# A change to a kernel

A Trainium2 kernel in Tile. Each change is traced through the code before it is run; then its result is given, and at the end why.

## The inputs

From the reference program:

~~~python
D_MODEL = 1024
BATCH = 1
SEQ = 1024
DEPTH = 2
D_MIX = 2 * D_MODEL
W_POOL = D_MIX // 4
W_FFT = D_MIX // 4
W_SSD = D_MIX // 4
W_ATTN = D_MIX - W_POOL - W_FFT - W_SSD
POOL_WINDOWS = (2, 4, 8, 16)
POOL_GC = W_POOL // len(POOL_WINDOWS)
SSD_HEAD_DIM = 64
SSD_HEADS = W_SSD // SSD_HEAD_DIM
SSD_GROUPS = 2
SSD_STATE = 128
CONV_K = 4
CONV_LEFT = 2
CONV_CH = W_SSD + 2 * SSD_GROUPS * SSD_STATE
CHUNK = 128
HEAD_DIM = 64
N_Q_HEADS = W_ATTN // HEAD_DIM
N_KV_HEADS = 2
Q_PER_KV = N_Q_HEADS // N_KV_HEADS
KV_W = N_KV_HEADS * HEAD_DIM
ROPE_AXIS_DIM = HEAD_DIM // 2
ROPE_THETA = 10000.0
GRID_W = 64
BLOCK_Q = CHUNK
N_META = 16
META_PAD = (-N_META) % CHUNK
NORM_EPS = 1e-6
SPLIT_SIZES = (W_POOL, W_POOL, W_FFT, W_FFT, CONV_CH, W_SSD, 2 * SSD_HEADS, W_ATTN, KV_W, KV_W, W_ATTN)
IN_COLS = sum(SPLIT_SIZES)
kernel_name = "hybrid_pool_fourier_ssd_gqa_encoder"
_drawn_inputs = setup_inputs
def setup_inputs(seed: int = 0) -> dict:
    key = jax.random.key(seed)
    ks = jax.random.split(key, 16)
    f32 = jnp.float32
    nrm = lambda k, shape, s: jax.random.normal(k, shape, f32) * s
    x = nrm(ks[0], (BATCH, SEQ, D_MODEL), 1.0)
    meta_tokens = nrm(ks[1], (N_META, D_MODEL), 1.0)
    norm_w = 1.0 + nrm(ks[2], (DEPTH, D_MODEL), 0.02)
    w_in = nrm(ks[3], (DEPTH, D_MODEL, IN_COLS), D_MODEL ** -0.5)
    w_out = nrm(ks[4], (DEPTH, D_MIX, D_MODEL), D_MIX ** -0.5)
    pool_w = nrm(ks[5], (DEPTH, len(POOL_WINDOWS), POOL_GC, POOL_GC), POOL_GC ** -0.5)
    pool_scale = 1.0 + nrm(ks[6], (DEPTH, W_POOL), 0.02)
    fourier_w = nrm(ks[7], (DEPTH, W_FFT, W_FFT), W_FFT ** -0.5)
    conv_w = nrm(ks[8], (DEPTH, CONV_K, CONV_CH), CONV_K ** -0.5)
    conv_b = nrm(ks[9], (DEPTH, CONV_CH), 0.02)
    dt0 = jnp.exp(jax.random.uniform(ks[10], (DEPTH, 2, SSD_HEADS), f32, np.log(1e-3), np.log(1e-1)))
    dt_bias = dt0 + jnp.log(-jnp.expm1(-dt0))
    a_log = jnp.log(jax.random.uniform(ks[11], (DEPTH, 2, SSD_HEADS), f32, 1.0, 16.0))
    d_skip = 1.0 + nrm(ks[12], (DEPTH, SSD_HEADS), 0.1)
    ssd_norm_w = 1.0 + nrm(ks[13], (DEPTH, W_SSD), 0.02)
    q_norm_w = 1.0 + nrm(ks[14], (DEPTH, HEAD_DIM), 0.02)
    k_norm_w = 1.0 + nrm(ks[15], (DEPTH, HEAD_DIM), 0.02)
    return {"x": x, "meta_tokens": meta_tokens, "norm_w": norm_w, "w_in": w_in, "w_out": w_out,
            "pool_w": pool_w, "pool_scale": pool_scale, "fourier_w": fourier_w,
            "conv_w": conv_w, "conv_b": conv_b, "dt_bias": dt_bias, "a_log": a_log,
            "d_skip": d_skip, "ssd_norm_w": ssd_norm_w, "q_norm_w": q_norm_w, "k_norm_w": k_norm_w}
def setup_inputs(seed=0):
    import zlib
    import numpy as np
    out = dict(_drawn_inputs(seed))
    spreads = {}
    factors = {'pool_scale': 8.0, 'conv_b': 2.744, 'ssd_norm_w': 4.53, 'q_norm_w': 8.0, 'k_norm_w': 8.0}
    for name, (base, spread) in spreads.items():
        noise = np.random.default_rng([zlib.crc32(name.encode()), seed]).standard_normal(out[name].shape)
        drawn = base * np.exp(spread * noise) if base else spread * noise
        out[name] = __import__('jax').numpy.asarray(drawn.astype(out[name].dtype))
    for name, factor in factors.items():
        out[name] = (out[name] * factor).astype(out[name].dtype)
    return out
~~~

## The kernel

This version passes the check below. Parts that the changes do not touch are left out, as marked.

~~~python
from contextlib import ExitStack
from itertools import islice
import numpy as np
import concourse.bass as bass
import concourse.tile as tile
from concourse import mybir
from concourse._compat import with_exitstack
F32 = mybir.dt.float32
F32R = mybir.dt.float32r
AF = mybir.ActivationFunctionType
ALU = mybir.AluOpType
AX = mybir.AxisListType
PSUM = bass.MemoryType.PSUM
# ... lines 14 to 16 left out
NM = 16
L = NM + SEQ
DEPTH = 2
EPS = 1e-6
CH = [(0, 348), (348, 346), (694, 346)]
SLOT = 1056
QC = 104
NQ = L // QC
# ... lines 25 to 28 left out
T_UP, T_GP, T_FA, T_FB, T_GF, T_XBC, T_Z, T_Q, T_K, T_V, T_GA = 0, 4, 8, 10, 12, 16, 24, 28, 32, 33, 34
NT = 38
V_NW, V_PS, V_CW, V_CB, V_SN, V_DS, V_QN, V_KN, V_DTB, V_AL = 0, 8, 12, 44, 52, 56, 60, 61, 62, 63
# ... lines 32 to 36 left out
def hybrid_trunk(ctx: ExitStack, tc: tile.TileContext, io, out, depth=DEPTH, taps=None):
    nc = tc.nc
    taps = taps or {}
    def tap(name, ap, idx=None):
        if name in taps:
            nc.sync.dma_start(taps[name] if idx is None else taps[name][idx], ap)
    const = ctx.enter_context(tc.tile_pool(name="const", bufs=1))
    bigp = ctx.enter_context(tc.tile_pool(name="bigp", bufs=1))
    wp = ctx.enter_context(tc.tile_pool(name="wp", bufs=2))
    smp = ctx.enter_context(tc.tile_pool(name="smp", bufs=2))
    psp = ctx.enter_context(tc.tile_pool(name="psp", bufs=2, space=PSUM))
    drp = ctx.enter_context(tc.tile_pool(name="drp", bufs=1, space=DRAM))
    ct = const.tile([128, NC], F32, name="ct")
    nc.sync.dma_start(ct, io["consts"])
    vecs = const.tile([128, DEPTH * NV], F32, name="vecs")
    nc.sync.dma_start(vecs, io["vecs"])
    ident = ct[:, C_ID:C_ID + 128]
    blk = ct[:, C_BLK:C_BLK + 128]
    ones = const.tile([128, 128], F32, name="ones")
    nc.vector.memset(ones, 1.0)
    epst = const.tile([128, 1], F32, name="epst")
    nc.vector.memset(epst, EPS)
    NBIG = 33
    uid = [0]
    def nm(s):
        uid[0] += 1
# ... lines 63 to 74 stand in the diff
        nc.scalar.copy(hi, src)
        nc.vector.tensor_tensor(lo, src, f(hi), op=ALU.subtract)
    def mm3(out_ps, ah, al, bh, bl, start, stop):
        nc.tensor.matmul(out_ps, ah, bh, start=start, stop=False)
        nc.tensor.matmul(out_ps, ah, bl, start=False, stop=False)
        nc.tensor.matmul(out_ps, al, bh, start=False, stop=stop)
    def rstd(ssum, cw, n, tag="n"):
        lt = sm(tag)
        nc.scalar.activation(lt[:, :cw], ssum, AF.Ln, bias=epst, scale=1.0 / n)
        y = sm(tag)
        nc.scalar.activation(y[:, :cw], lt[:, :cw], AF.Exp, scale=-0.5)
        u = sm(tag)
        nc.scalar.activation(u[:, :cw], y[:, :cw], AF.Square)
        nc.vector.scalar_tensor_tensor(u[:, :cw], ssum, n * EPS, u[:, :cw], op0=ALU.add, op1=ALU.mult)
        nc.vector.tensor_scalar(u[:, :cw], u[:, :cw], -0.5 / n, 1.5, op0=ALU.mult, op1=ALU.add)
        nc.vector.tensor_tensor(y[:, :cw], y[:, :cw], u[:, :cw], op=ALU.mult)
# ... lines 91 to 93 left out
    def vec(l, col, n=1):
        return vecs[:, l * NV + col:l * NV + col + n]
    def prenorm(l, h):
        hh = [big(F32R) for _ in range(8)]
        hl = [big(F32R) for _ in range(8)]
        for c0, cw in CH:
            ss = ps("xx")
            for d in range(8):
                sq = sm()
                nc.scalar.activation(sq[:, :cw], h[d][:, c0:c0 + cw], AF.Square)
                nc.tensor.matmul(ss[:, :cw], ones, sq[:, :cw], start=(d == 0), stop=(d == 7))
            rs = rstd(ss[:, :cw], cw, D)
            for d in range(8):
                t = sm()
                nc.vector.scalar_tensor_tensor(t[:, :cw], h[d][:, c0:c0 + cw], vec(l, V_NW + d), rs[:, :cw], op0=ALU.mult, op1=ALU.mult)
                split(hh[d][:, c0:c0 + cw], hl[d][:, c0:c0 + cw], t[:, :cw])
        return hh, hl
    def wsplit(raw, kk, cols=128):
        wh = wp.tile([128, 8, 128], F32R, name=nm("wh"), tag="wh", bufs=2)
        wl = wp.tile([128, 8, 128], F32R, name=nm("wl"), tag="wl", bufs=2)
        split(wh[:, :kk, :cols], wl[:, :kk, :cols], raw)
        return wh, wl
    def wraw(src, kk, cols=128):
        w = wp.tile([128, 8, 128], F32, name=nm("wr"), tag="wr", bufs=2)
        nc.sync.dma_start(w[:, :kk, :cols], src)
        return w[:, :kk, :cols]
    def proj(s, w, evac, cols=128):
        wh, wl = w
        for ci, (c0, cw) in enumerate(CH):
            p = ps("mm")
            for k in range(8):
                mm3(p[:cols, :cw], wh[:, k, :cols], wl[:, k, :cols], s.hh[k][:, c0:c0 + cw], s.hl[k][:, c0:c0 + cw], k == 0, k == 7)
            evac(ci, c0, cw, p[:cols, :cw])
            yield
    def win(l, t):
        return wsplit(wraw(io["w1"][l, t], 8), 8)
    def proj_copy(s, w, off=0):
        t = big()
        yield from proj(s, w, lambda ci, c0, cw, p: nc.scalar.copy(t[:, off + c0:off + c0 + cw], p))
        return t
    def spill(l, s, t0, n, key):
        dst = drp.tile([n, 128, L], F32, name=nm("gd"))
        s.gd[key] = dst
        for i in range(n):
            def evac(ci, c0, cw, p):
                t = sm("s")
                nc.scalar.copy(t[:, :cw], p)
                nc.sync.dma_start(dst[i, :, c0:c0 + cw], t[:, :cw])
            yield from proj(s, win(l, t0 + i), evac)
            yield
    def gate(s, key, i):
        g = big()
        nc.sync.dma_start(g[:, :L], s.gd[key][i])
# ... lines 147 to 176 stand in the diff
        nc.vector.memset(u[:, 0:8], 0.0)
        nc.vector.memset(u[:, 8 + L:16 + L], 0.0)
        yield from proj(s, win(l, T_UP + g), lambda ci, c0, cw, p: nc.scalar.copy(u[:, 8 + c0:8 + c0 + cw], p))
        yield
        gt = gate(s, "p", g)
        yield
        pw = sm()[:, :128]
        nc.sync.dma_start(pw, io["pool_w"][l, g])
        pws = sm(dt=F32R)
        pwh, pwl = pws[:, :128], pws[:, 128:256]
        split(pwh, pwl, pw)
        cur, m = u, 1
        while m < w:
            nxt = big()
            if m == 1:
                a, b = 1, 0
                lo, n = 1, L + 15
            else:
                a, b = m // 2, -(m // 2)
# ... lines 196 to 202 stand in the diff
        if e1:
            nc.vector.tensor_tensor(cur[:, 8 + L - e1:8 + L], cur[:, 8 + L - e1:8 + L], rc[:, 12:12 + e1], op=ALU.mult)
        o = big()
# ... lines 206 to 214 stand in the diff
    def fft_tables(l, s):
        cc = big()
        nc.sync.dma_start(cc[:, :1026], io["cc"])
        t = [big() for _ in range(4)]
        cN = t[2][0:1, 512:512 + 257]
        nc.sync.dma_start(cN, io["cn"])
# ... lines 221 to 223 left out
        nc.sync.dma_start(a[0], io["fw"][l, 0])
        nc.sync.dma_start(a[1], io["fw"][l, 1])
        nc.sync.dma_start(t[2][1:128, 0:512], io["fw"][l, 2, 1:128])
        nc.sync.dma_start(a[3], io["fw"][l, 3])
        nc.sync.dma_start(wn, io["fw"][l, 2, 0:1])
# ... lines 229 to 234 left out
        for c in range(2):
            p = ps("xx")
# ... lines 237 to 240 left out
            split(o[:, 0:512], o[:, 512:1024], p)
            s.m1.append(o)
        for c in range(2):
            p = ps("xx")
# ... lines 245 to 247 left out
            split(o[:, 0:512], o[:, 512:1024], p)
            s.m2.append(o)
        p = ps("xx")
        for m in range(2):
            nc.tensor.matmul(p[0:1, :], cc[:, m * 257 + 256:m * 257 + 257], we[m], start=(m == 0), stop=False)
        nc.tensor.matmul(p[0:1, :], cN[:, 256:257], wn, start=False, stop=True)
        s.mn = big(F32R)[0:1, :1024]
        split(s.mn[:, 0:512], s.mn[:, 512:1024], p[0:1, :])
        yield
    def fft_proj(l, s):
        s.fe, s.fo = [], []
        for i in range(2):
            a = wraw(io["w1"][l, T_FA + i], 8)
            b = wraw(io["w1"][l, T_FB + i], 8)
            e_, o_ = big(), big()
            e = e_[:, :1024].rearrange("p (k c) -> p k c", c=128)
            o = o_[:, :1024].rearrange("p (k c) -> p k c", c=128)
            nc.vector.tensor_tensor(e, a, b, op=ALU.add)
            nc.vector.tensor_tensor(o, a, b, op=ALU.subtract)
            if i == 0:
                nc.vector.tensor_copy(e[:, :, 0:1], a[:, :, 0:1])
                nc.vector.tensor_copy(o[:, :, 0:1], b[:, :, 0:1])
            for kind, w in ((0, e), (1, o)):
                u = yield from proj_copy(s, wsplit(w, 8))
                fo = big()
                if kind == 0:
                    nc.vector.tensor_copy(fo[:, 0:HALF + 1], u[:, 0:HALF + 1])
                    nc.vector.tensor_tensor(fo[:, 1:HALF], u[:, 1:HALF], u[:, HALF + 1:L][:, ::-1], op=ALU.add)
                else:
                    nc.vector.memset(fo[:, 0:1], 0.0)
                    nc.vector.tensor_tensor(fo[:, 1:HALF], u[:, 1:HALF], u[:, HALF + 1:L][:, ::-1], op=ALU.subtract)
                    if i == 0:
                        y = big()[0:1, 0:HALF + 1]
                        nc.vector.tensor_copy(y, u[0:1, 0:HALF + 1])
                        nc.vector.tensor_tensor(y[:, 1:HALF], u[0:1, 1:HALF], u[0:1, HALF + 1:L][:, ::-1], op=ALU.add)
                        ny = big(F32R)
                        s.nyh, s.nyl = ny[0:1, 0:HALF + 1], ny[0:1, 528:528 + HALF + 1]
                        split(s.nyh, s.nyl, y)
                n = HALF + 1 - kind
                r = big(F32R)
                split(r[:, 0:n], r[:, 528:528 + n], fo[:, 0:n])
                (s.fe, s.fo)[kind].append(r)
                yield
    def fft_inner(l, s):
        s.uc, s.us = [], []
        for n in range(5):
            n0 = n * 128
            for kind in range(2):
                nn = min(128, HALF + 1 - kind - n0)
                src, m = ((s.fe, s.m1), (s.fo, s.m2))[kind]
                p = ps("xx")
# ... lines 299 to 306 left out
    def fft_outer(l, s):
        y = [big() for _ in range(4)]
        for ki, (k0, kw) in enumerate(KCH):
# ... lines 310 to 314 left out
            for d in range(4):
                pa, pb = ps("xx"), ps("xx")
# ... lines 317 to 330 left out
        s.fy = y
# ... lines 332 to 335 left out
    def qk_chunk(l, s, wcol, c0, cw, p):
        raw = sm("q")
# ... lines 338 to 340 left out
        ss = ps("xx")
# ... lines 342 to 353 left out
    def att_kv(l, s):
        s.k1 = [big(F32R) for _ in range(2)]
        s.k3 = [big(F32R) for _ in range(2)]
        for v in range(2):
            nc.vector.memset(f(s.k3[v])[64:65, :L], 1.0)
        def evac(ci, c0, cw, p):
            r = qk_chunk(l, s, V_KN, c0, cw, p)
            cs = slice(c0, c0 + cw)
            for v in range(2):
                src = r[64 * v:64 * v + 64, :cw]
                nc.scalar.copy(s.k1[v][0:64, cs], src)
                nc.scalar.copy(s.k1[v][64:128, cs], src)
                nc.vector.tensor_tensor(s.k3[v][0:64, cs], src, f(s.k1[v])[64 * v:64 * v + 64, cs], op=ALU.subtract)
        yield from proj(s, win(l, T_K), evac)
        yield
        vt = yield from proj_copy(s, win(l, T_V))
        s.vt = [big(F32R)[:, :1024].rearrange("p (k v c) -> p k v c", v=2, c=128) for _ in range(2)]
        s.vt.append(wp.tile([128, 1, 2, 128], F32R, name=nm("vt"), tag="vt", bufs=1))
        for k0 in range(0, KT, 4):
            kn = min(4, KT - k0)
            rows = 128 if k0 < 8 else L - 1024
            p = ps("xx")
            for k in range(kn):
                nc.tensor.transpose(p[:rows, k * 128:k * 128 + 128], vt[:, (k0 + k) * 128:(k0 + k) * 128 + rows], ident)
            pv = p[:rows, :kn * 128].rearrange("p (k v c) -> p k v c", v=2, c=64)
            for v in range(2):
                hi = s.vt[k0 // 4][:rows, 0:kn, v, 0:64]
                lo = s.vt[k0 // 4][:rows, 0:kn, v, 64:128]
                split(hi, lo, pv[:, :, v])
        yield
    def att_q(l, s, t):
        s1 = [big(F32R) for _ in range(2)]
        def evac(ci, c0, cw, p):
            r = qk_chunk(l, s, V_QN, c0, cw, p)
            cs = slice(c0, c0 + cw)
            for e in range(2):
                src = r[64 * e:64 * e + 64, :cw]
                hi = s1[e][64 * e:64 * e + 64, cs]
                nc.scalar.copy(hi, src)
                nc.vector.tensor_tensor(s1[e][64 - 64 * e:128 - 64 * e, cs], src, f(hi), op=ALU.subtract)
        yield from proj(s, win(l, T_Q + t), evac)
        s.s1[t] = s1
        yield
    def att_max(l, s, t):
        s1, k1 = s.s1[t], s.k1[t // 2]
        mx = wp.tile([128, KT, 2, 3], F32, name=nm("mx"), tag="mx", bufs=2)
        nc.vector.memset(mx[:, KT - 1], 0.0)
        s.q2[t] = [big(F32R) for _ in range(2)]
        for e in range(2):
            nc.gpsimd.dma_start(s.q2[t][e][0:64, :L], s1[e][64 * e:64 * e + 64, :L])
        for e in range(2):
            for q in range(KT):
                qn = min(128, L - q * 128)
                for ci, (c0, cw) in enumerate(CH):
                    p = ps("sc")
                    nc.tensor.matmul(p[:qn, :cw], s1[e][:, q * 128:q * 128 + qn], k1[:, c0:c0 + cw], start=True, stop=True)
                    nc.vector.tensor_reduce(mx[:qn, q, e, ci:ci + 1], p[:qn, :cw], axis=AX.X, op=ALU.max)
                yield
        mneg = wp.tile([128, KT, 33], F32, name=nm("mneg"), tag="mneg", bufs=2)
        nc.vector.memset(mneg, 0.0)
        for e in range(2):
            nc.vector.tensor_reduce(mneg[:, :, 32 * e], mx[:, :, e], axis=AX.X, op=ALU.max, negate=True)
        for q0 in range(0, KT, 4):
            p = ps("xx")
            n = 0
            for q in range(q0, min(q0 + 4, KT)):
                qn = min(128, L - q * 128)
                nc.tensor.transpose(p[:33, n:n + qn], mneg[:qn, q, :], ident[:qn, :qn])
                n += qn
            for e in range(2):
                nc.scalar.copy(s.q2[t][e][64:65, q0 * 128:q0 * 128 + n], p[32 * e:32 * e + 1, :n])
        yield
    def att_main(l, s, t):
# ... lines 427 to 429 left out
        for c0, cw in CH:
            cs = slice(c0, c0 + cw)
            sums = None
            for e in range(2):
                r = slice(64 * e, 64 * e + 64)
                pv = ps("pv")
                acc = wp.tile([128, 348], F32, name=nm("acc"), tag="acc", bufs=2)
                first = None
                for k in range(KT):
                    kn = min(128, L - k * 128)
                    kr = slice(k * 128, k * 128 + kn)
                    p = ps("sc")
                    nc.tensor.matmul(p[:kn, :cw], k1[:, kr], s1[e][:, cs], start=True, stop=False)
                    nc.tensor.matmul(p[:kn, :cw], k3[0:65, kr], q2[e][0:65, cs], start=False, stop=True)
                    pf = wp.tile([128, 348], F32, name=nm("pf"), tag="pf", bufs=3)
# ... lines 445 to 447 left out
                    nc.vector.tensor_copy(ph[:kn, :cw], pf[:kn, :cw])
                    nc.vector.tensor_tensor(pl[:kn, :cw], pf[:kn, :cw], f(ph)[:kn, :cw], op=ALU.subtract)
                    nc.tensor.matmul(pv[:, :cw], s.vt[k // 4][:kn, k % 4, v, :], ph[:kn, :cw], start=(k == 0), stop=False)
                    nc.tensor.matmul(pv[:, :cw], s.vt[k // 4][:kn, k % 4, v, :], pl[:kn, :cw], start=False, stop=(k == KT - 1))
                    if k == 0:
                        first = pf
                    elif k == 1:
                        nc.gpsimd.tensor_tensor(acc[:, :cw], first[:, :cw], pf[:, :cw], op=ALU.add)
                    else:
                        nc.gpsimd.tensor_tensor(acc[:kn, :cw], acc[:kn, :cw], pf[:kn, :cw], op=ALU.add)
                    yield
                if sums is None:
                    sums = ps("xx")
                nc.tensor.matmul(sums[r, :cw], ones[:, :64], acc[:, :cw], start=True, stop=True)
                top = sm("a")
# ... lines 463 to 471 stand in the diff
        yield
    def ssd_dt(l, s):
        raw = wp.tile([128, 8, 128], F32, name=nm("wr"), tag="wr", bufs=2)
        nc.sync.dma_start(raw[:, :, :40], io["wdt"][l])
        x = big()
        yield from proj(s, wsplit(raw[:, :, :40], 8, 40),
             lambda ci, c0, cw, p: nc.scalar.activation(x[:40, c0:c0 + cw], p, AF.Identity, bias=vec(l, V_DTB)[:40]), cols=40)
        e, u, dt = big(), big(), big()
        R = slice(0, 40)
        nc.scalar.activation(e[R, :L], x[R, :L], AF.Abs)
        nc.scalar.activation(e[R, :L], e[R, :L], AF.Exp, scale=-1.0)
        nc.vector.tensor_scalar(u[R, :L], e[R, :L], 1.0, None, op0=ALU.add)
        nc.vector.scalar_tensor_tensor(e[R, :L], u[R, :L], 1.0, e[R, :L], op0=ALU.subtract, op1=ALU.subtract)
        nc.scalar.activation(u[R, :L], u[R, :L], AF.Ln)
        nc.vector.tensor_tensor(u[R, :L], u[R, :L], e[R, :L], op=ALU.subtract)
        nc.vector.scalar_tensor_tensor(dt[R, :L], x[R, :L], 0.0, u[R, :L], op0=ALU.max, op1=ALU.add)
        a = wp.tile([40, 1], F32, name=nm("a"), tag="a", bufs=1)
        nc.scalar.activation(a, vec(l, V_AL)[R], AF.Exp)
        nc.vector.tensor_scalar(a, a, -1.0, None, op0=ALU.mult)
        da = big()
        nc.vector.tensor_scalar(da[R, :L], dt[R, :L], a, None, op0=ALU.mult)
# ... lines 493 to 495 left out
        t1 = big()
# ... lines 497 to 499 left out
        cs = t1[R, :L].rearrange("p (q t) -> p q t", t=QC)
# ... lines 501 to 504 left out
        nc.vector.tensor_tensor(e3, ce.unsqueeze(2).broadcast_to([40, NQ, QC]), cs, op=ALU.subtract)
        nc.scalar.activation(e[R, :L], e[R, :L], AF.Exp)
        nc.vector.tensor_tensor(t1[64:104, :L], e[R, :L], dt[R, :L], op=ALU.mult)
        ecs = u
        nc.scalar.activation(ecs[R, :L], t1[R, :L], AF.Exp)
        dec = wp.tile([40, NQ], F32, name=nm("dec"), tag="dec", bufs=1)
        nc.scalar.activation(dec, ce, AF.Exp)
        csd = drp.tile([NQ, 2, 8, QC], F32, name=nm("csd"))
        ecd = drp.tile([NQ, 2, 8, QC], F32, name=nm("ecd"))
        ded = drp.tile([2, 8, NQ], F32, name=nm("ded"))
        for i, r in ((0, slice(0, 8)), (1, slice(32, 40))):
            nc.sync.dma_start(csd[:, i].rearrange("q r t -> r q t"), t1[r, :L].rearrange("p (q t) -> p q t", t=QC))
            nc.sync.dma_start(ecd[:, i].rearrange("q r t -> r q t"), ecs[r, :L].rearrange("p (q t) -> p q t", t=QC))
            nc.sync.dma_start(ded[i], dec[r])
        s.csd, s.ecd = csd, ecd
# ... lines 520 to 525 stand in the diff
                base = q
            o = (q - base) * 144
            nc.tensor.transpose(p[:QC, o:o + 104], t1[:104, q * QC:(q + 1) * QC], ident[:104, :104])
            nc.tensor.transpose(p[:QC, o + 104:o + 144], dt[:40, q * QC:(q + 1) * QC], ident[:40, :40])
            if q % 3 == 2 or q == NQ - 1:
# ... lines 531 to 535 left out
                s.tok += [t[:QC, o + 144 * i:o + 144 * i + 144] for i in range(n)]
        yield
    def ssd_conv(l, s, t):
        x = big()
        nc.vector.memset(x[:, 0:2], 0.0)
# ... lines 541 to 547 stand in the diff
        yield
    def ssd_tok(s, q):
        qs = slice(q * QC, (q + 1) * QC)
        px = ps("sc")
        for j in range(4):
            nc.tensor.transpose(px[:QC, j * 128:j * 128 + 128], s.xbc[j][:, qs], ident)
# ... lines 554 to 572 stand in the diff
            d = s.decb[:, i, :, q].rearrange("p (a j) -> p j a", j=4)
            for a in range(2):
# ... lines 575 to 609 stand in the diff
            px, bt = ssd_tok(s, q)
            xx = big()
            xt, xw = xx[:QC, :512], xx[:QC, 512:1024]
            nc.scalar.copy(xt, px[:QC])
# ... lines 614 to 659 stand in the diff
            s.z.append(gate(s, "z", j))
        yield
    def ssd_fin(l, s):
        for c0, cw in CH:
# ... lines 664 to 670 stand in the diff
                nc.tensor.matmul(ss[:, :cw], ones, sq[:, :cw], start=(j == 0), stop=(j == 3))
# ... lines 672 to 678 stand in the diff
        for g in gens:
            for _ in g:
                pass
    def weave(*streams):
        st = [[iter(g), n, 0] for g, n in streams]
        while st:
            x = min(st, key=lambda x: (x[2] + 0.5) / x[1])
            x[2] += 1
            if next(x[0], StopIteration) is StopIteration:
                st.remove(x)
            else:
                yield
# ... lines 691 to 723 stand in the diff
        run(fft_outer(l, s), mark="fft outer")
        run(fft_mix(l, s), mark="fft mix")
# ... lines 726 to 745 stand in the diff
    return b.astype(np.uint32).view(np.float32)
def _constants():
    f32 = np.float32
# ... lines 749 to 760 left out
    sc = 1.0 / np.sqrt(float(L) * 512.0)
# ... lines 762 to 769 left out
    dl = np.zeros((2, 5, 128, 1048), f32)
# ... lines 771 to 778 left out
    rows = np.repeat(np.arange(16, dtype=f32), 64)
    cols = np.tile(np.arange(64, dtype=f32), 16)
    z = np.zeros(NM, f32)
    rows, cols = np.concatenate([z, rows]), np.concatenate([z, cols])
# ... lines 783 to 790 left out
def _layout(i):
# ... lines 792 to 795 left out
    cols = [np.arange(s0, s0 + 128) for s0 in starts]
# ... lines 797 to 801 left out
    cols = np.concatenate(cols)
    w1 = w_in[:, :, cols].reshape(DEPTH, 8, 128, NT, 128).transpose(0, 3, 2, 1, 4)
    perm = np.array([0, 2, 4, 6, 1, 3, 5, 7])
    r40 = np.concatenate([perm] * 4 + [8 + perm])
    wdt = w_in[:, :, o_dt + r40].reshape(DEPTH, 8, 128, 40).transpose(0, 2, 1, 3)
    w2 = a["w_out"].reshape(DEPTH, 4, 4, 128, 8, 128).transpose(0, 1, 4, 3, 2, 5)
    fw = a["fourier_w"]
    rows = np.concatenate([np.arange(256), [256], np.arange(511, 384, -1), np.arange(384, 256, -1)])
# ... lines 810 to 817 left out
    xT = np.concatenate([a["meta_tokens"], a["x"][0]], 0).T
# ... lines 819 to 821 left out
def kernel(**inputs):
# ... lines 823 to 826 left out
    io = {k: nc.dram_tensor(k, v.shape, mybir.dt.from_np(v.dtype), kind="ExternalInput").ap() for k, v in arrays.items()}
# ... lines 828 to 832 left out
~~~

## The check

Each version is built for the chip and then run in the instruction-level simulator with its race detector on. The run must end, and the outputs must be finite and agree with the reference within bounds. A version can fail by a data race, a semaphore race, a deadlock, NaN or inf, wrong values, a read of memory that it has not written, or a refusal by the build. The simulator fills memory that was never written with NaN and refuses most reads of bytes that still belong to an earlier tile. Tile gives a tile its slot at its first write; tiles of one tag take their slots in the order in which the code first writes them, while other ready work may be reordered; a deadlock over slots is found when the kernel is built.

## Change 1, to the kernel above

~~~diff
--- before.py
+++ after.py
@@ -63,12 +63,12 @@
         return f"{s}{uid[0]}"
     def big(dt=F32):
         return bigp.tile([128, SLOT], dt, name=nm("big"), tag="big", bufs=NBIG)
-    SMB = {"n": 5, "q": 5, "s": 2, "a": 3, "c": 2}
+    SMB = {"n": 5, "q": 5, "s": 3, "a": 3, "c": 2}
     def sm(tag="n", dt=F32):
-        return smp.tile([128, 348], dt, name=nm("sm"), tag="sm" + tag, bufs=SMB[tag])
+        return smp.tile([128, 348], dt, name=nm("sm" + tag), tag="sm" + tag, bufs=SMB[tag])
     PSB = {"mm": 2, "sc": 3, "pv": 1, "xx": 2}
     def ps(tag):
-        return psp.tile([128, 512], F32, name=nm("ps"), tag=tag, bufs=PSB[tag])
+        return psp.tile([128, 512], F32, name=nm("ps" + tag), tag=tag, bufs=PSB[tag])
     def f(ap):
         return ap.bitcast(F32)
     def split(hi, lo, src):
@@ -147,30 +147,35 @@
         return silu_(g)
     def silu_(t):
         nc.scalar.activation(t[:, :L], t[:, :L], AF.Silu)
+        tc.keep_in_program_order(nc.scalar.preload_act_table_set("natural_log_exp_and_others"))
         return t
     def outproj(l, g, mixed, src, dst, keep=None):
         mh = [big(F32R) for _ in range(4)]
         ml = [big(F32R) for _ in range(4)]
-        for k in range(4):
+        for c0, cw in CH:
+            for k in range(4):
+                split(mh[k][:, c0:c0 + cw], ml[k][:, c0:c0 + cw], mixed[k][:, c0:c0 + cw])
+        for d in range(8):
+            rows = slice(d * 128, d * 128 + 128)
+            wh, wl = wsplit(wraw(io["w2"][l, g, d], 4), 4)
+            if keep is not None and src is not None:
+                nc.sync.dma_start(keep[d][:, :L], src[rows])
             for c0, cw in CH:
-                split(mh[k][:, c0:c0 + cw], ml[k][:, c0:c0 + cw], mixed[k][:, c0:c0 + cw])
-        yield
-        for d in range(8):
-            if keep is not None:
-                ht = keep[d]
-            else:
-                ht = big()
-            if src is not None:
-                nc.sync.dma_start(ht[:, :L], src(d))
-            wh, wl = wsplit(wraw(io["w2"][l, g, d], 4), 4)
-            for c0, cw in CH:
+                if keep is None:
+                    ht = sm("s")[:, :cw]
+                    nc.sync.dma_start(ht, src[rows, c0:c0 + cw])
+                else:
+                    ht = keep[d][:, c0:c0 + cw]
                 p = ps("mm")
                 for k in range(4):
                     mm3(p[:, :cw], wh[:, k], wl[:, k], mh[k][:, c0:c0 + cw], ml[k][:, c0:c0 + cw], k == 0, k == 3)
-                nc.vector.tensor_tensor(ht[:, c0:c0 + cw], ht[:, c0:c0 + cw], p[:, :cw], op=ALU.add)
-            if dst is not None:
-                nc.sync.dma_start(dst(d), ht[:, dst.c0:L] if hasattr(dst, "c0") else ht[:, :L])
-            yield
+                nc.vector.tensor_tensor(ht, ht, p[:, :cw], op=ALU.add)
+                if dst is not None and keep is None:
+                    nc.sync.dma_start(dst[rows, c0:c0 + cw], ht)
+                yield
+            if dst is not None and keep is not None:
+                skip = L - dst.shape[1]
+                nc.sync.dma_start(dst[rows], keep[d][:, skip:L])
     def pool_group(l, s, g):
         w = WINDOWS[g]
         u = big()
@@ -196,7 +201,6 @@
                 lo, n = m, L + 16 - 2 * m
             nc.gpsimd.tensor_tensor(nxt[:, lo:lo + n], cur[:, lo - (1 if m == 1 else m // 2):lo - (1 if m == 1 else m // 2) + n], cur[:, lo + (0 if m == 1 else m // 2):lo + (0 if m == 1 else m // 2) + n], op=ALU.add)
             cur, m = nxt, 2 * m
-        dh, dl = big(F32R), big(F32R)
         rc = ct[:, C_RC + 24 * g:C_RC + 24 * g + 24]
         e0, e1 = w // 2, w // 2 - 1
         nc.vector.tensor_tensor(cur[:, 8:8 + e0], cur[:, 8:8 + e0], rc[:, 0:e0], op=ALU.mult)
@@ -206,9 +210,10 @@
         for c0, cw in CH:
             d = sm()
             nc.vector.scalar_tensor_tensor(d[:, :cw], cur[:, 8 + c0:8 + c0 + cw], 1.0 / w, u[:, 8 + c0:8 + c0 + cw], op0=ALU.mult, op1=ALU.subtract)
-            split(dh[:, c0:c0 + cw], dl[:, c0:c0 + cw], d[:, :cw])
+            dh, dl = sm(dt=F32R), sm(dt=F32R)
+            split(dh[:, :cw], dl[:, :cw], d[:, :cw])
             p = ps("xx")
-            mm3(p[:, :cw], pwh, pwl, dh[:, c0:c0 + cw], dl[:, c0:c0 + cw], True, True)
+            mm3(p[:, :cw], pwh, pwl, dh[:, :cw], dl[:, :cw], True, True)
             nc.vector.scalar_tensor_tensor(o[:, c0:c0 + cw], p[:, :cw], vec(l, V_PS + g), gt[:, c0:c0 + cw], op0=ALU.mult, op1=ALU.mult)
         s.mix[g] = o
         yield
@@ -463,9 +468,12 @@
                 nc.scalar.copy(top[r, :cw], pv[0:64, :cw])
                 nc.vector.tensor_tensor(o[r, cs], top[r, :cw], pv[64:128, :cw], op=ALU.add)
                 yield
-            ri = sm("a")
-            nc.vector.reciprocal(ri[:, :cw], sums[:, :cw])
-            nc.vector.tensor_tensor(o[:, cs], o[:, cs], ri[:, :cw], op=ALU.mult)
+            ri, rn = sm("a"), sm("a")
+            nc.scalar.activation(ri[:, :cw], sums[:, :cw], AF.Ln)
+            nc.scalar.activation(ri[:, :cw], ri[:, :cw], AF.Exp, scale=-1.0)
+            nc.vector.tensor_tensor(rn[:, :cw], ri[:, :cw], sums[:, :cw], op=ALU.mult)
+            nc.vector.scalar_tensor_tensor(ri[:, :cw], rn[:, :cw], 2.0, ri[:, :cw], op0=ALU.subtract, op1=ALU.mult)
+            nc.vector.scalar_tensor_tensor(o[:, cs], ri[:, :cw], -1.0, o[:, cs], op0=ALU.mult, op1=ALU.mult)
         g = silu_((yield from proj_copy(s, win(l, T_GA + t))))
         nc.vector.tensor_tensor(o[:, :L], o[:, :L], g[:, :L], op=ALU.mult)
         s.mix[12 + t] = o
@@ -520,6 +528,7 @@
         s.decb = wp.tile([128, 2, 8, NQ], F32, name=nm("decb"), tag="decb", bufs=1)
         nc.sync.dma_start(s.decb, ded.rearrange("a r q -> (a r q)").partition_broadcast(128))
         s.tok = []
+        nc.vector.tensor_scalar(t1[0:40, :L], t1[0:40, :L], -1.0, None, op0=ALU.mult)
         for q in range(NQ):
             if q % 3 == 0:
                 p = ps("xx")
@@ -541,7 +550,7 @@
         nc.vector.memset(x[:, 2 + L:4 + L], 0.0)
         yield from proj(s, win(l, T_XBC + t), lambda ci, c0, cw, p: nc.scalar.copy(x[:, 2 + c0:2 + c0 + cw], p))
         y = big()
-        nc.vector.tensor_scalar(y[:, :L], x[:, 0:L], vec(l, V_CW + t), vec(l, V_CB + t), op0=ALU.mult, op1=ALU.add)
+        nc.scalar.activation(y[:, :L], x[:, 0:L], AF.Identity, bias=vec(l, V_CB + t), scale=vec(l, V_CW + t))
         for j in range(1, 4):
             nc.vector.scalar_tensor_tensor(y[:, :L], x[:, j:j + L], vec(l, V_CW + 8 * j + t), y[:, :L], op0=ALU.mult, op1=ALU.add)
         s.xbc[t] = silu_(y)
@@ -554,19 +563,18 @@
         pb = ps("xx")
         for g in range(2):
             nc.tensor.transpose(pb[:QC, g * 128:g * 128 + 128], s.xbc[4 + g][:, qs], ident)
-        bt = sm()[:QC, :256]
+        bt = sm("q")[:QC, :256]
         nc.scalar.copy(bt, pb[:QC, :256])
         return px, bt
     def hv(ap):
         return ap.rearrange("p (j a c) -> p j a c", a=2, c=64)
-    def ssd_state(s, i, q, px, bt, st, xw):
+    def ssd_state(s, i, q, x, bt, st, xw, new):
         w = s.tok[q][:, 64 + 32 * i:72 + 32 * i].rearrange("p (a j) -> p j a", j=4)
         for a in range(2):
-            nc.vector.tensor_tensor(hv(xw)[:, :, a], hv(px[:QC])[:, :, a], w[:, :, a].unsqueeze(2).broadcast_to([QC, 4, 64]), op=ALU.mult)
+            nc.vector.tensor_tensor(hv(xw)[:, :, a], hv(x[:QC])[:, :, a], w[:, :, a].unsqueeze(2).broadcast_to([QC, 4, 64]), op=ALU.mult)
         p = ps("pv")
         for g in range(2):
             nc.tensor.matmul(p[:, g * 256:g * 256 + 256], bt[:, g * 128:g * 128 + 128], xw[:, g * 256:g * 256 + 256], start=True, stop=True)
-        new = s.st[i][:, 512 * (q % 2):512 * (q % 2) + 512]
         if st is None:
             nc.scalar.copy(new, p)
         else:
@@ -575,35 +583,29 @@
                 nc.gpsimd.tensor_tensor(hv(new)[:, :, a], hv(st)[:, :, a], d[:, :, a].unsqueeze(2).broadcast_to([128, 4, 64]), op=ALU.mult)
             nc.vector.tensor_tensor(new, new, p, op=ALU.add)
         return new
-    def ssd_off(s, i, q, st, tag, e):
+    def ssd_off(s, q, st, tag):
         qs = slice(q * QC, (q + 1) * QC)
         p = ps(tag)
         for j in range(4):
             nc.tensor.matmul(p[:, j * QC:(j + 1) * QC], st[:, j * 128:j * 128 + 128], s.xbc[6 + j // 2][:, qs], start=True, stop=True)
-        e = e[:, :4 * QC].rearrange("p (j t) -> p j t", t=QC)
-        for a in range(2):
-            nc.sync.dma_start(e[64 * a:64 * a + 64], s.ecd[q, i, 4 * a:4 * a + 4].partition_broadcast(64))
-        return p[:, :4 * QC].rearrange("p (j t) -> p j t", t=QC), e
+        return p[:, :4 * QC]
     def ssd_bwd(l, s):
-        s.y = [big() for _ in range(4)]
-        s.st = [big(), big()]
+        s.sb = {}
         st = None
-        for q in range(NQ - 1, -1, -1):
-            qs = slice(q * QC, (q + 1) * QC)
-            if st is None:
-                for j in range(4):
-                    nc.gpsimd.memset(s.y[j][:, qs], 0.0)
-            else:
-                p, e = ssd_off(s, 1, q, st, "xx", big())
-                for j in range(4):
-                    nc.vector.tensor_tensor(s.y[j][:, qs], p[:, j], e[:, j], op=ALU.mult)
-            if q > 0:
-                px, bt = ssd_tok(s, q)
-                st = ssd_state(s, 1, q, px, bt, st, big()[:QC, :512])
+        for q in range(NQ - 1, 0, -1):
+            px, bt = ssd_tok(s, q)
+            xw = big()[:QC, :512]
+            if q % 2:
+                t = big()
+            st = ssd_state(s, 1, q, px, bt, st, xw, t[:, 512 * (q % 2):512 * (q % 2) + 512])
+            s.sb[q - 1] = st
             yield
     def ssd_fwd(l, s):
         st = None
+        sf = big()
+        s.y = [s.xbc[j] for j in range(4)]
         mf, mb = ct[:QC, C_MF:C_MF + QC], ct[:QC, C_MB:C_MB + QC]
+        vr = lambda t: t[:, :8 * QC].rearrange("p (r t) -> p r t", t=QC)
         for q in range(NQ):
             qs = slice(q * QC, (q + 1) * QC)
             tok = s.tok[q]
@@ -614,46 +616,45 @@
             pc = ps("xx")
             for g in range(2):
                 nc.tensor.matmul(pc[:QC, g * QC:(g + 1) * QC], s.xbc[4 + g][:, qs], s.xbc[6 + g][:, qs], start=True, stop=True)
-            cf = sm()[:QC, :2 * QC].rearrange("p (g t) -> p g t", t=QC)
-            cb = sm()[:QC, :2 * QC].rearrange("p (g t) -> p g t", t=QC)
+            cf = sm("q")[:QC, :2 * QC].rearrange("p (g t) -> p g t", t=QC)
+            cb = sm("q")[:QC, :2 * QC].rearrange("p (g t) -> p g t", t=QC)
             pcv = pc[:QC, :2 * QC].rearrange("p (g t) -> p g t", t=QC)
             nc.vector.tensor_tensor(cf, pcv, mf.unsqueeze(1).broadcast_to([QC, 2, QC]), op=ALU.mult)
             nc.vector.tensor_tensor(cb, pcv, mb.unsqueeze(1).broadcast_to([QC, 2, QC]), op=ALU.mult)
-            rf, rb = big(), big()
-            vr = lambda t: t[:QC, :8 * QC].rearrange("p (r t) -> p r t", t=QC)
-            nc.sync.dma_start(vr(rf), s.csd[q, 0].partition_broadcast(QC))
-            nc.sync.dma_start(vr(rb), s.csd[q, 1].partition_broadcast(QC))
-            rf, rb = vr(rf), vr(rb)
-            ee = vr(big())
-            gg = vr(big())
+            rf, rb = vr(big()[:QC]), vr(big()[:QC])
+            nc.sync.dma_start(rf, s.csd[q, 0].partition_broadcast(QC))
+            nc.sync.dma_start(rb, s.csd[q, 1].partition_broadcast(QC))
+            e = vr(big())
+            for a in range(2):
+                nc.sync.dma_start(e[64 * a:64 * a + 64].rearrange("p (i j) t -> p i j t", i=2), s.ecd[q, :, 4 * a:4 * a + 4].partition_broadcast(64))
             for r in range(8):
-                nc.vector.tensor_scalar(rb[:, r], rb[:, r], tok[:, 32 + r:33 + r], None, op0=ALU.subtract)
-                nc.vector.scalar_tensor_tensor(ee[:, r], rf[:, r], tok[:, r:r + 1], rb[:, r], op0=ALU.subtract, op1=ALU.min)
-            nc.scalar.activation(ee, ee, AF.Exp)
+                nc.scalar.activation(rb[:, r], rb[:, r], AF.Identity, bias=tok[:, 32 + r:33 + r])
+                nc.vector.scalar_tensor_tensor(rf[:, r], rf[:, r], tok[:, r:r + 1], rb[:, r], op0=ALU.add, op1=ALU.min)
+            nc.scalar.activation(rf, rf, AF.Exp)
             for r in range(8):
                 g = (r % 4) // 2
-                nc.vector.tensor_scalar(gg[:, r], cb[:, g], tok[:, 136 + r:137 + r], None, op0=ALU.mult)
-                nc.vector.scalar_tensor_tensor(gg[:, r], cf[:, g], tok[:, 104 + r:105 + r], gg[:, r], op0=ALU.mult, op1=ALU.add)
-            nc.gpsimd.tensor_tensor(gg, gg, ee, op=ALU.mult)
+                nc.scalar.activation(rb[:, r], cb[:, g], AF.Copy, scale=tok[:, 136 + r:137 + r])
+                nc.vector.scalar_tensor_tensor(rb[:, r], cf[:, g], tok[:, 104 + r:105 + r], rb[:, r], op0=ALU.mult, op1=ALU.add)
+            nc.gpsimd.tensor_tensor(rb, rb, rf, op=ALU.mult)
+            if q > 0:
+                pf = ssd_off(s, q, st, "pv")
+                nc.vector.tensor_tensor(e[:, 0:4], pf.rearrange("p (j t) -> p j t", t=QC), e[:, 0:4], op=ALU.mult)
+            if q < NQ - 1:
+                pb = ssd_off(s, q, s.sb[q], "sc")
+                nc.vector.tensor_tensor(e[:, 4:8], pb.rearrange("p (j t) -> p j t", t=QC), e[:, 4:8], op=ALU.mult)
+            if 0 < q < NQ - 1:
+                nc.gpsimd.tensor_tensor(e[:, 0:4], e[:, 0:4], e[:, 4:8], op=ALU.add)
+            y = e[:, 4:8] if q == 0 else e[:, 0:4]
             pd = ps("xx")
             for r in range(8):
                 a, j = r // 4, r % 4
                 h = 2 * j + a
-                nc.tensor.matmul(pd[64 * a:64 * a + 64, j * QC:(j + 1) * QC], xt[:, h * 64:h * 64 + 64], gg[:, r], start=True, stop=True)
-            pdv = pd[:, :4 * QC].rearrange("p (j t) -> p j t", t=QC)
-            if st is not None:
-                eb = big()
-                p, e = ssd_off(s, 0, q, st, "pv", eb)
-                tmp = eb[:, 512:512 + 4 * QC].rearrange("p (j t) -> p j t", t=QC)
-                nc.vector.tensor_tensor(tmp, p, e, op=ALU.mult)
-                nc.vector.tensor_tensor(tmp, tmp, pdv, op=ALU.add)
-                for j in range(4):
-                    nc.gpsimd.tensor_tensor(s.y[j][:, qs], s.y[j][:, qs], tmp[:, j], op=ALU.add)
-            else:
-                for j in range(4):
-                    nc.vector.tensor_tensor(s.y[j][:, qs], s.y[j][:, qs], pdv[:, j], op=ALU.add)
+                nc.tensor.matmul(pd[64 * a:64 * a + 64, j * QC:(j + 1) * QC], xt[:, h * 64:h * 64 + 64], rb[:, r], start=True, stop=True)
+            nc.vector.tensor_tensor(y, y, pd[:, :4 * QC].rearrange("p (j t) -> p j t", t=QC), op=ALU.add)
+            for j in range(4):
+                nc.vector.scalar_tensor_tensor(s.y[j][:, qs], s.xbc[j][:, qs], vec(l, V_DS + j), y[:, j], op0=ALU.mult, op1=ALU.add)
             if q < NQ - 1:
-                st = ssd_state(s, 0, q, xt, bt, st, xw)
+                st = ssd_state(s, 0, q, xt, bt, st, xw, sf[:, 512 * (q % 2):512 * (q % 2) + 512])
             yield
     def ssd_z(l, s):
         for j in range(4):
@@ -664,7 +665,6 @@
             cs = slice(c0, c0 + cw)
             ss = ps("xx")
             for j in range(4):
-                nc.vector.scalar_tensor_tensor(s.y[j][:, cs], s.xbc[j][:, cs], vec(l, V_DS + j), s.y[j][:, cs], op0=ALU.mult, op1=ALU.add)
                 nc.vector.tensor_tensor(s.y[j][:, cs], s.y[j][:, cs], s.z[j][:, cs], op=ALU.mult)
                 sq = sm()
                 nc.scalar.activation(sq[:, :cw], s.y[j][:, cs], AF.Square)
@@ -672,7 +672,7 @@
             rs = rstd(ss[:, :cw], cw, 512)
             for j in range(4):
                 nc.vector.scalar_tensor_tensor(s.y[j][:, cs], s.y[j][:, cs], vec(l, V_SN + j), rs[:, :cw], op0=ALU.mult, op1=ALU.mult)
-        yield
+            yield
     def run(*gens, mark=None):
         if MARKS is not None and mark:
             MARKS.append((mark, len(nc.cur_bb.bb.instructions)))
@@ -691,33 +691,30 @@
     def chain(*gens):
         for g in gens:
             yield from g
-    def dsrc(t):
-        return lambda d: t[d * 128:(d + 1) * 128, :]
+    nc.scalar.preload_act_table_set("natural_log_exp_and_others")
     h = [big() for _ in range(8)]
     for d in range(8):
         nc.sync.dma_start(h[d][:, :L], io["xT"][d * 128:(d + 1) * 128, :])
-    hsrc = dsrc(io["xT"])
+    hsrc = io["xT"]
     for l in range(depth):
         s = S()
         s.mix, s.s1, s.q2, s.xbc, s.z, s.gd = {}, {}, {}, {}, [], {}
         s.hh, s.hl = prenorm(l, h)
         for d in range(8):
             tap(f"hn{l}", f(s.hh[d])[:, :L], d)
-        run(att_kv(l, s), att_q(l, s, 0), att_max(l, s, 0), mark="kvq")
         fill = chain(spill(l, s, T_GP, 4, "p"), spill(l, s, T_GF, 4, "f"), spill(l, s, T_Z, 4, "z"))
+        run(weave((chain(att_kv(l, s), att_q(l, s, 0), att_max(l, s, 0)), 28), (islice(fill, 9), 9)), mark="kvq")
         for t in range(4):
             side = [att_q(l, s, t + 1), att_max(l, s, t + 1)] if t < 3 else []
-            run(weave((att_main(l, s, t), 64), (chain(*side), 24), (islice(fill, 12), 12)), mark=f"att{t}")
+            run(weave((att_main(l, s, t), 64), (chain(*side), 24), (islice(fill, 7), 7)), mark=f"att{t}")
         d0 = drp.tile([D, L], F32, name=nm("hd"))
         d1 = drp.tile([D, L], F32, name=nm("hd"))
         for t in range(4):
             tap(f"mix{l}", s.mix[12 + t][:, :L], 12 + t)
-        run(outproj(l, 3, [s.mix[12 + t] for t in range(4)], hsrc, dsrc(d0)), mark="out att")
-        run(*[pool_group(l, s, g) for g in range(4)], mark="pool")
+        run(weave((outproj(l, 3, [s.mix[12 + t] for t in range(4)], hsrc, d0), 24), (chain(*[pool_group(l, s, g) for g in range(4)]), 20), (fill, 1)), mark="out att, pool")
         for t in range(4):
             tap(f"mix{l}", s.mix[t][:, :L], t)
-        run(outproj(l, 0, [s.mix[t] for t in range(4)], dsrc(d0), dsrc(d1)), mark="out pool")
-        run(fft_proj(l, s), mark="fft proj")
+        run(weave((outproj(l, 0, [s.mix[t] for t in range(4)], d0, d1), 24), (fft_proj(l, s), 16)), mark="out pool, fft proj")
         run(ssd_dt(l, s), mark="dt")
         run(*[ssd_conv(l, s, t) for t in range(8)], mark="conv")
         run(fft_tables(l, s), fft_inner(l, s), mark="fft inner")
@@ -726,20 +723,17 @@
         for t in range(4):
             tap(f"mix{l}", s.fy[t][:, :L], 4 + t)
         run(ssd_bwd(l, s), mark="bwd")
-        run(ssd_fwd(l, s), mark="fwd")
         h = [big() for _ in range(8)]
-        run(outproj(l, 1, s.fy, dsrc(d1), None, h), mark="out fft")
+        run(weave((ssd_fwd(l, s), 10), (outproj(l, 1, s.fy, d1, None, h), 24)), mark="fwd, out fft")
         run(ssd_z(l, s), ssd_fin(l, s), mark="fin")
         for t in range(4):
             tap(f"mix{l}", s.y[t][:, :L], 8 + t)
         if l < depth - 1:
             d2 = drp.tile([D, L], F32, name=nm("hd"))
-            hsrc = dsrc(d2)
-            run(outproj(l, 2, s.y, None, hsrc, h), mark="outproj(l, 2, s.y, None, hsrc, h))")
+            hsrc = d2
+            run(outproj(l, 2, s.y, None, d2, h), mark="out ssd")
         else:
-            fin = dsrc(out)
-            fin.c0 = NM
-            run(outproj(l, 2, s.y, None, fin, h), mark="outproj(l, 2, s.y, None, fin, h))")
+            run(outproj(l, 2, s.y, None, out, h), mark="out ssd")
 def _rnd12(x):
     b = np.ascontiguousarray(x, np.float32).view(np.uint32).astype(np.uint64)
     b = (b + 0x7FF + ((b >> 12) & 1)) & 0xFFFFF000
~~~

### Trace

1. Hunks in order.
- a. `SMB["s"]` 2 to 3; tile names gain the tag.
- b. `silu_` gains `preload_act_table_set` under `keep_in_program_order`; ScalarE only.
- c. `outproj`: `src` and `dst` become APs; `ht` is `sm("s")` per chunk or a slice of `keep[d]`; a yield after each chunk; `skip` for the last store.
- d. `pool_group`: `dh`, `dl` move from tag "big" to tag "smn" (5 slots).
- e. `att_main`: reciprocal replaced by Ln, Exp and a Newton step; `ri`, `rn` in "sma" (3 slots); reads PSUM `sums`.
- f. `ssd_dt`: `t1[0:40]` negated before the transposes.
- g. `ssd_conv`: first tap moves to ScalarE.
- h. `ssd_tok`: `bt` moves to "smq".
- i. `ssd_state` takes `new`; `ssd_off` loses `e`; `ssd_bwd` stores states in `s.sb`.
- j. `ssd_fwd`: `s.y` aliases `s.xbc[0:4]`; `rf`, `rb` reused; `e` holds both directions; PSUM tags "pv", "sc", "xx".
- k. `ssd_fin` loses the skip term.
- l. Driver: new weaves, `islice` counts 9 and 7, `h` taken before `ssd_fwd`.

2. Hunk a: 348 × 4 = 1392 bytes, padded to 1408, more per partition. The growth is small and the total cannot be formed, since `NC`, `NV` and some tiles are left out.

3. Hunk b: the set holds exp and ln, as the Trainium skill's "ScalarE: Activation LUTs" states; it also says a compiler pass puts a load before any activation that needs one. The preload writes no tile, and its ordering ties it only to ScalarE neighbours.

4. Hunk c: with `keep is None`, each chunk is loaded, added to and stored; the chunks 0:348, 348:694, 694:1040 cover L = 1040. `d0` is complete before the call that reads it, and `d1` likewise. "fwd, out fft": `keep[d][:, :L]` is loaded from `d1` before the first add. Last call: `out` having SEQ columns gives `skip` = 16 = `NM`, the old `c0`; for `d2`, `skip` = 0. "sms" tiles are also taken by `spill`, but each dies inside one segment.

5. Hunk d: can "smn" deadlock? First writes: `pw`, `pws`, `d`, `dh`, `dl` make five. `pw` dies after `split(pwh, pwl, pw)`, `pws` lives through all three chunks. Chunk 1: `d` takes the slot of `pw`; `dh` takes the old `d` slot, freed after its split; `dl` waits for `mm3` of chunk 0, which needs nothing later. Live peak is `pws` plus three, so four of five. If slots went round by number, the seventh tile would wait on `pws`, which chunk 2 still reads; Tile takes any free slot, so no cycle forms. The woven `outproj` takes no "smn" tile.

6. Hunk e: values. `ri` = 1/s approximately, `rn` = ri·s, then `ri` = (rn − 2)·ri = −(refined reciprocal), then `o` = (ri·−1)·o. The sign is right. `sums` is positive because the row maximum contributes about exp(0); both halves are written by the matmuls for e = 0, 1. Each VectorE instruction has one PSUM input at most. "sma": the two `top` tiles are dead after their adds, so `ri` and `rn` fit. `sums` holds one "xx" slot across yields exactly as long as before.

7. Hunk f: the negation must follow the other readers of `t1[R]`: `e3`, `ecs`, `dec` (via `ce`) and the `csd` DMAs all stand earlier in the code, and Tile tracks write-after-read on the tile. Rows 64:104 are untouched. So `tok[:, 0:40]` = −cs while `csd` keeps +cs. The new `rb + tok[32+r]` and `(rf + tok[r]) min rb` equal the old subtractions. `ssd_state` reads columns 64+ and 96+, unchanged.

8. Hunk g: Identity computes in·scale + bias with both as per-partition fp32 pointers, the same formula. In hunk j, `AF.Copy` carries a pointer scale and no bias, an SBUF to SBUF operation ScalarE can do.

9. Hunk i: q = 9: `t` = new tile, columns 512:1024, `st` None, copy from `p`; stored as `s.sb[8]`. q = 8: same `t`, columns 0:512, reads the other half. q = 7: new tile. q = 1: fifth tile, `s.sb[0]`. The old code used, at chunk q, the state made at q+1, which is `s.sb[q]` for q = 0..8. Each is written before its read.

10. Hunk j, aliasing. At chunk q, `s.xbc[j][:, qs]` for j < 4 is read by the `ssd_tok` transposes, then overwritten with x·D + y. Later chunks use other columns, `ssd_state` uses the copy `xt`, and `ssd_bwd` is finished in program order. The skip term dropped in hunk k reappears here once.

11. `e`: `ecd[q, :, 4a:4a+4]` lands at index i·4 + j for partitions 64a..64a+63, so 0:4 is forward and 4:8 backward; 832 columns, all written. The source has runs of 416 contiguous elements, two per partition, and the destination names each element once. q = 0: only backward, `y = e[:, 4:8]`. q = 5: both, summed into 0:4. q = 9: forward only. `sf` halves alternate: q = 0 writes 0:512, q = 1 reads it and writes 512:1024.

12. PSUM and "smq" in `ssd_fwd`: "pv" (1 slot): `pf` is read out before `ssd_state` writes its `p`. "xx": `pb`, `pc`, `pd` die in turn. "sc": `px` and the new `pb`, two of three. "smq": `bt`, `cf`, `cb`, three of five. `outproj` uses "mm" only.

13. "big" (33 slots) in "fwd, out fft". The weave key is 0.5/24 against 0.5/10, so `outproj` goes first. Live: `s.fy` 4, `s.xbc` 8, `s.sb` 5, `mh`/`ml` 8, token tiles (lines 531 to 535 are left out; the offset `o` suggests two, four at most). That is 27 to 29, plus `h[0]`; `s.fy` then dies: 24 to 26. `hh`, `hl` died after the conv. `h[d]` is first written at trip 3d, so by the end 8 + 8 + 8 + `sf` 1 + `xx`, `rf`, `rb`, `e` 4 = 29, plus tokens and `s.sb`. `h[7]` arrives at step 22, key 21.5/24 = 0.896, after fwd step q = 8 (0.85). At q = 8 `h` has 7 tiles (trip 18, key 0.77; q = 7 has 0.75), `s.sb` has 1: 7+8+8+1+4+1 = 29. At q = 7: six `h`, 1 tile: 28. At q = 4 (0.45): four `h`, 3 tiles: 28. At q = 9: 29. With tokens, which also die by chunk, the peak is 31 or less with two tiles and 33 at worst with four.

14. "out att, pool": `hh`/`hl` 16, `mh`/`ml` 8, attention mixes 4 give 28; those mixes die after the splits: 24. Group 3: three finished `o`, `u`, `gt`, `cur`, `nxt`, then `o`: 24 + 7 = 31. The removal of `dh`, `dl` and `ht` from "big" keeps it under 33.

15. i = 1: two `r`, `ny`, `e_`, `o_`, `u`, `fo`, `r` give at most 32, since they are not all live at once; for kind 1, `e_` is dead and a third `r` is live, still at most 32. By then `outproj` may have freed `mh`. Tag "wr" (2 slots): `a`, `b` die after the add, subtract and copies in the same segment. Tags "wh", "wl": each of two streams holds one pair across yields; fits 2. In attention three streams exist; a third pair would wait on matmuls later in TensorE's stream.

16. Following that: `proj` holds `wh` over three steps. `att_main` projects only at its end (steps 61 to 63), when the side chain (22 steps plus stop, last key 22.5/24 = 0.94; step 61 has 60.5/64 = 0.945) is done. In "kvq" there are two streams. A fill left mid-projection across runs holds one pair: 9 = 2×4 + 1, so yes; with `att_q` that makes two, and `att_main` joins only after `att_q`. Totals: 9 + 28 = 37 of 48 steps; `(fill, 1)` has 11 left, one mid-projection: spill 9 has done one chunk. In "out att, pool" its key is 0.5, then 1.5, so `fill` holds a pair while `outproj` and `pool_group` each want one, and `pool_group` holds its pair over three steps while `outproj` holds one throughout.

17. At the start: `outproj` step 1 (0.021) takes the second pair, and `pool_group` step 1 (0.025) writes a third. It must wait for `outproj` d = 0 or the fill's half-done tile to finish; chunks 1, 2 of `outproj` are traced later. Tile may reorder ready work, so those chunks can go first unless they need a tag slot ordered after a blocked tile. Chunk 1's `ps("mm")` is first written after pool's chunk-0 `ps("mm")`, which waits on the blocked `wh`. The fill's remaining chunks also stand behind it in "mm". Neither holder can release: a cycle.

18. The left-out lines do not touch this: `spill` yields 3 + 1 per tile, and step 37 = 9×4 + 1 leaves one chunk done. The values and reads traced above close. The slot cycle on "wh"/"wl" against the "mm" order in layer 0 holds on every schedule and should be found at build. Forecast: deadlock.

Verdict before the run: it deadlocks (chance of passing: 12 in 100).

### Result

The version deadlocked.

~~~text
DeadlockException: Deadlock detected!
Tile a4385_19859 (needed by I-19860, InstActivation from kernel.py::497) is waiting for a slot of tag 'a' of pool 'wp' (bufs=1); all of that tag's slots are held by a1950_8290.
Tile smc2545_11991 (needed by I-11993, InstDMACopy from kernel.py::353) is waiting for a slot of tag 'smc' of pool 'smp' (bufs=2); all of that tag's slots are held by smc2535_11935, smc2536_11936.
Tile mx3142_14389 (needed by I-14390, InstMemset from kernel.py::405) is waiting for a slot of tag 'mx' of pool 'wp' (bufs=2); all of that tag's slots are held by mx2615_12433, mx2778_13085.
Tile mneg3403_15259 (needed by I-15260, InstMemset from kernel.py::418) is waiting for a slot of tag 'mneg' of pool 'wp' (bufs=2); all of that tag's slots are held by mneg2686_12725, mneg3037_13927.
Tile wh1629_6116 (needed by I-6118, InstTensorCopy from kernel.py::75) is waiting for a slot of tag 'wh' of pool 'wp' (bufs=2); all of that tag's slots are held by wh1598_5923, wh1623_6090.
Tile wr1648_6293 (needed by I-6294, InstDMACopy from kernel.py::118) is waiting for a slot of tag 'wr' of pool 'wp' (bufs=2); all of that tag's slots are held by wr1628_6114, wr1638_6232.
Tile sms1643_6255 (needed by I-6256, InstDMACopy from kernel.py::166) is waiting for a slot of tag 'sms' of pool 'smp' (bufs=3); all of that tag's slots are held by sms1632_6146, sms1635_6189, sms1641_6238.
If the tiles on a line above must be live at the same time, raise bufs= for their tag or give some of them another tag.
  line 823, in kernel: with tile.TileContext(nc) as tc:
~~~

## Trying a fix

Steps 16 and 17 found it: `wh1629_6116` waits while `wh1598_5923` and `wh1623_6090` hold both slots; the `wr`, `sms` and layer 1 lines follow. A repair must leave two projecting streams; putting `fill` ahead of the pool groups in one stream does, without more SBUF.

~~~diff
--- before.py
+++ after.py
@@ -712,5 +712,5 @@
         for t in range(4):
             tap(f"mix{l}", s.mix[12 + t][:, :L], 12 + t)
-        run(weave((outproj(l, 3, [s.mix[12 + t] for t in range(4)], hsrc, d0), 24), (chain(*[pool_group(l, s, g) for g in range(4)]), 20), (fill, 1)), mark="out att, pool")
+        run(weave((outproj(l, 3, [s.mix[12 + t] for t in range(4)], hsrc, d0), 24), (chain(fill, *[pool_group(l, s, g) for g in range(4)]), 31)), mark="out att, pool")
         for t in range(4):
             tap(f"mix{l}", s.mix[t][:, :L], t)
~~~

The half-done spill holds one pair and `outproj` the other; the second stream takes a new pair only after its old one is read out, so "wh" and "wl" stay at two. The other weaves also have at most two pairs live. "sms" tiles die within a segment, and the "big" peak stays near 31. What remains is a fault that the build hid: the left-out token tiles in "big" or the new table preloads. Chance of passing: 80 in 100.

The patched version passed the check.

The pass bears out the cause: without a third projecting stream the deadlock is gone. It does not prove the other hunks one by one, and the patched version was not run on a chip. The patch cures the fault and gives up only `fill` as a stream of its own, so the pool groups now start after it. "A repair must leave two projecting streams" is too strong: a third "wh"/"wl" slot is another place, if SBUF allows.

## Why change 1 failed

The deciding rule comes from the check, not from a skill page: tiles of one tag are first written in code order. The pool group's first "mm" tile cannot be written before its blocked weights, so every "mm" tile that the code writes after it waits too, even where the holders of the "wh" slots need it to finish. The message lists only waits for a slot and so names no "mm" tile, but its `sms` line fits: by their numbers `sms1632_6146` and `sms1635_6189` are the `ht` tiles of chunks 1 and 2 of `outproj`'s first trip, still held because their sums never came.

Before the change `islice` drew 4 × 12 = 48 steps, which is all of `fill`, and `outproj` and the pool groups ran apart, so no third weight pair was called for.

On a chip. The build stops while the instructions are being ordered, so no program exists and nothing reaches a chip.

The trace in hindsight. Steps 16 and 17 decided it, with the right cause; 37 = 9 × 4 + 1 and the keys 0.021 and 0.025 recount correctly.

Step 16 says "22 steps plus stop". The side chain has 23: `att_q` yields 3 + 1 and `att_max` 18 + 1, so its stop comes at 23.5/24, after step 61 of `att_main`. The conclusion stands, because `att_q` projects only in its first three steps.

Step 13 guessed the token tiles from left-out lines; the pass with 33 slots shows that "big" suffices, not what the exact peak is. Step 4 assumed the shape of `out`, step 7 the source of `ce`, and step 8 the pointer scale on `AF.Copy`. The patched version leaves these lines as they were, so its pass speaks for them, in the simulator only.

To carry over. When a change weaves generators or alters `islice` counts, work out where each generator is left suspended and count the tiles of each tag held across yields against `bufs`. If one tile too many is needed, check whether the holders' remaining work needs anything that waits for the blocked tile, such as a tile of another tag that stands behind one whose first write depends on the blocked tile.
